# A change to a kernel

A Trainium2 kernel in raw Bass for eight cores. Each change is traced through the code before it is run; then its result is given, and at the end why.

## The inputs

From the reference program:

~~~python
D_MODEL = 1024
BATCH = 16
SEQ = 256
DEPTH = 2
DEC_BATCH = 4
DEC_SEQ = 1024
PAST_LEN = 512
GRID_W = 64
HEAD_DIM = 64
N_Q_HEADS = D_MODEL // 128
N_KV_HEADS = 2
GROUP = N_Q_HEADS // N_KV_HEADS
WINDOW = 128
ATTN_BLOCK = 128
ROPE_THETA = 10000.0
ROPE_AXIS_DIM = HEAD_DIM // 2
LRU_WIDTH = D_MODEL // 2
LRU_BLOCKS = 8
LRU_BLOCK_DIM = LRU_WIDTH // LRU_BLOCKS
LRU_CONV = 4
LRU_C = 8.0
CONF_WIDTH = D_MODEL // 2
CONF_CONV = 31
N_BRANCH = 3
BRANCH_WIDTH = D_MODEL // 2
Q_WIDTH = N_Q_HEADS * HEAD_DIM
KV_WIDTH = N_KV_HEADS * HEAD_DIM
IN_WIDTH = Q_WIDTH + 2 * KV_WIDTH + LRU_WIDTH + 2 * CONF_WIDTH
IN_SPLITS = (Q_WIDTH, Q_WIDTH + KV_WIDTH, Q_WIDTH + 2 * KV_WIDTH, Q_WIDTH + 2 * KV_WIDTH + LRU_WIDTH)
D_FF = 2816
FFN_CONV = 3
N_MOD = 6
ALPHA = (2 * DEPTH) ** 0.25
BETA = (8 * DEPTH) ** -0.25
LN_EPS = 1e-5
NEG_INF = -1e30
def setup_inputs(seed: int = 0) -> dict:
    key = jax.random.key(seed)
    ks = iter(jax.random.split(key, 48))
    f32 = jnp.float32
    def nrm(shape, scale):
        return jax.random.normal(next(ks), shape, f32) * scale
    u = jax.random.uniform(next(ks), (DEPTH, 2, LRU_WIDTH), f32, 0.9, 0.999)
    a_base = u ** (1.0 / LRU_C)
    lru_lambda = jnp.log(a_base) - jnp.log1p(-a_base)
    D = D_MODEL
    return {
        'x_prompt': nrm((BATCH, SEQ, D), 1.0),
        'x_sample': nrm((DEC_BATCH, DEC_SEQ, D), 1.0),
        'cache_k': nrm((DEC_BATCH, DEPTH, PAST_LEN, N_KV_HEADS, HEAD_DIM), 1.0),
        'cache_v': nrm((DEC_BATCH, DEPTH, PAST_LEN, N_KV_HEADS, HEAD_DIM), 1.0),
        'state_lru': nrm((DEC_BATCH, DEPTH, 2, LRU_WIDTH), 0.5),
        'c': nrm((DEC_BATCH, D), 1.0),
        'c_ctx': nrm((D,), 1.0),
        'w_mod': nrm((DEPTH, D, N_MOD * D), 0.5 * D ** -0.5),
        'b_mod': nrm((DEPTH, N_MOD * D), 0.01),
        'w_in': nrm((DEPTH, D, IN_WIDTH), D ** -0.5),
        'attn_sink': nrm((DEPTH, N_Q_HEADS), 1.0),
        'lru_conv_w': nrm((DEPTH, LRU_CONV, LRU_WIDTH), LRU_CONV ** -0.5),
        'lru_conv_b': nrm((DEPTH, LRU_WIDTH), 0.02),
        'lru_wa': nrm((DEPTH, 2, LRU_BLOCKS, LRU_BLOCK_DIM, LRU_BLOCK_DIM), LRU_BLOCK_DIM ** -0.5),
        'lru_ba': nrm((DEPTH, 2, LRU_WIDTH), 0.02),
        'lru_wx': nrm((DEPTH, 2, LRU_BLOCKS, LRU_BLOCK_DIM, LRU_BLOCK_DIM), LRU_BLOCK_DIM ** -0.5),
        'lru_bx': nrm((DEPTH, 2, LRU_WIDTH), 0.02),
        'lru_lambda': lru_lambda,
        'conf_dw_w': nrm((DEPTH, CONF_CONV, CONF_WIDTH), CONF_CONV ** -0.5),
        'conf_dw_b': nrm((DEPTH, CONF_WIDTH), 0.02),
        'conf_ln_g': 1.0 + nrm((DEPTH, CONF_WIDTH), 0.02),
        'conf_ln_b': nrm((DEPTH, CONF_WIDTH), 0.02),
        'w_branch': nrm((DEPTH, N_BRANCH, BRANCH_WIDTH, D), BRANCH_WIDTH ** -0.5),
        'w_merge': nrm((DEPTH, D, N_BRANCH * D), D ** -0.5),
        'b_merge': nrm((DEPTH, N_BRANCH * D), 0.02),
        'w_out': nrm((DEPTH, D, D), BETA * D ** -0.5),
        'ln1_g': 1.0 + nrm((DEPTH, D), 0.02),
        'ln1_b': nrm((DEPTH, D), 0.02),
        'ffn_w_up': nrm((DEPTH, D, 2 * D_FF), D ** -0.5),
        'ffn_conv_w': nrm((DEPTH, FFN_CONV, 2 * D_FF), FFN_CONV ** -0.5),
        'ffn_conv_b': nrm((DEPTH, 2 * D_FF), 0.02),
        'ffn_w_down': nrm((DEPTH, D_FF, D), BETA * D_FF ** -0.5),
        'ln2_g': 1.0 + nrm((DEPTH, D), 0.02),
        'ln2_b': nrm((DEPTH, D), 0.02),
    }
~~~

## The kernel

This version passes the check below. Parts that the changes do not touch are left out, as marked.

~~~python
from contextlib import ExitStack
import itertools
import numpy as np
import concourse.bass as bass
import concourse.mybir as mybir
from concourse.bass_utils import run_bass_kernel_spmd
F32 = mybir.dt.float32
BF16 = mybir.dt.bfloat16
AF = mybir.ActivationFunctionType
ALU = mybir.AluOpType
D = 1024
T = 1024
DEPTH = 2
NSEG = 4
SEG = 256
# ... lines 16 to 94 left out
        self.ins = ins
    def then_inc(self, sig, event):
        sig.mark(event)
        if self.ins is not None:
            self.ins.then_inc(sig.sem, sig.step)
class Lane:
# ... lines 101 to 103 left out
    def wait_ge(self, sig, event):
        if self.e is None:
            return
        v = sig.value[event]
        if self.seen.get(sig, 0) < v:
            self.e.wait_ge(sig.sem, v)
            self.seen[sig] = v
# ... lines 111 to 114 left out
    def activation(self, out, in_, func, **kw):
        return Ins(self.e and self.e.activation(out=out, in_=in_, func=func, **kw))
    def tensor_tensor(self, out, in0, in1, op):
        return Ins(self.e and self.e.tensor_tensor(out=out, in0=in0, in1=in1, op=op))
    def tensor_scalar(self, out, in0, scalar1, op0, scalar2=0.0, op1=ALU.add):
        return Ins(self.e and self.e.tensor_scalar(out=out, in0=in0, scalar1=scalar1, scalar2=scalar2, op0=op0, op1=op1))
    def scalar_tensor_tensor(self, out, in0, scalar, in1, op0, op1):
        return Ins(self.e and self.e.scalar_tensor_tensor(out=out, in0=in0, scalar=scalar, in1=in1, op0=op0, op1=op1))
    def tensor_tensor_scan(self, out, data0, data1, initial, op0, op1):
        return Ins(self.e and self.e.tensor_tensor_scan(out=out, data0=data0, data1=data1, initial=initial, op0=op0, op1=op1))
    def tensor_copy(self, out, in_):
        return Ins(self.e and self.e.tensor_copy(out=out, in_=in_))
# ... lines 127 to 154 left out
        before = self.held.get(b)
# ... lines 156 to 158 left out
def build_program():
    nc = bass.Bass("TRN2", target_bir_lowering=False)
# ... lines 161 to 172 left out
    flag_d = din("flag", [128, 1])
# ... lines 174 to 196 left out
    flag = sb("flag", [128, 1], F32)
    ctxb = sb("ctxb", [128, 1], F32)
    h0t = sb("h0t", [128, DEPTH * 8], F32)
# ... lines 200 to 208 left out
    lruw = sb("lruw", [128, 16, 128], BF16)
    lrudg = sb("lrudg", [128, 16, 128], BF16)
    esink = sb("esink", [128, DEPTH, 8], F32)
    fin = sb("fin", [128, 32], F32)
    fint = sb("fint", [32, 128], F32)
    fcwf = sb("fcwf", [128, DEPTH, 2, 2, NFF], F32)
    attnT = sb("attnT", [128, 4, T], BF16)
    lruT = sb("lruT", [128, 4, T], BF16)
    confT = sb("confT", [128, 4, T], BF16)
    xbpad2 = sb("xbpad", [128, 4 * NSEG * XBP], BF16)
    xbpad = xbpad2[:, :].rearrange("p (c s t) -> p c s t", c=4, s=NSEG)
    upad2 = sb("upad", [128, 4 * NSEG * UPP], BF16)
    u4 = upad2[:, :].rearrange("p (g s t) -> p g s t", g=4, s=NSEG)
    u4f = upad2[:, :].rearrange("p (g t) -> p g t", g=4)
    confT2 = confT[:, :, :].rearrange("p c t -> p (c t)")
    URAW = [confT2[:, i * NSEG * UPP:(i + 1) * NSEG * UPP] for i in range(2)]
    urows = [u.rearrange("p (s t) -> p s t", s=NSEG) for u in URAW]
    SBYTES = 60 * 1024
    arena = sb("arena", [128, SBYTES // 4], F32)
    arena_b = arena[:].bitcast(BF16)
    psum = es.enter_context(nc.psum_tensor("ps", [128, 8, 512], F32))
    def shaped(ap, free):
        if len(free) == 1:
            return ap
        if len(free) == 2:
            return ap.rearrange("p (a b) -> p a b", a=free[0])
        if len(free) == 3:
            return ap.rearrange("p (a b c) -> p a b c", a=free[0], b=free[1])
        return ap.rearrange("p (a b c d) -> p a b c d", a=free[0], b=free[1], c=free[2])
    def af32(off, shape):
        n = int(np.prod(shape[1:]))
        return shaped(arena[0:shape[0], off // 4:off // 4 + n], shape[1:])
    def abf(off, shape):
        n = int(np.prod(shape[1:]))
# ... lines 243 to 248 stand in the diff
        return slice(th * 512, (th + 1) * 512)
    def V(l, name, col=0, n=1):
        o = _VOFF[name] + col
        return vecs[:, l, o:o + n]
    XIN = [af32(i * 4096, [128, 1024]) for i in range(8)]
    qT = abf(0, [128, 4, T])
    kT = abf(8192, [128, 2, T])
    ckT = abf(12288, [128, 2, 512])
    NPT = 6
    pt = [abf(16384 + i * 2048, [128, 2, 512]) for i in range(NPT)]
    kraw = af32(16384, [128, T])
    vraw = af32(20480, [128, T])
    vaug = abf(28672, [128, 4, 8, 128])
    cvaug = abf(36864, [128, 4, 4, 128])
    ktok = af32(40960, [128, 8, 128])
    vtok = af32(45056, [128, 8, 128])
    ckf = af32(49152, [128, 4, 128])
    cksf = af32(51200, [128, 4, 128])
    rsh = (af32(14336, [128, 512]), af32(55296, [128, 512]))
    rt1 = (af32(53248, [128, 512]), af32(57344, [128, 512]))
    rd = af32(57344, [128, 512])
    ob = af32(59392, [128, 512])
    xl = [af32(i * 4096, [128, T]) for i in range(2)]
    xlb = abf(8192, [128, T])
    w4 = [abf(10240, [128, 32, 32]), confT2[:, 2 * NSEG * UPP:2 * NSEG * UPP + 1024].rearrange("p (a b) -> p a b", a=32)]
    Ib = [[af32(12288 + (2 * i + d) * 4096, [128, T]) for d in range(2)] for i in range(2)]
    Ab = [af32(28672 + d * 4096, [128, T]) for d in range(2)]
    Sb = [af32(36864 + d * 4096, [128, T]) for d in range(2)]
    cvo = af32(45056, [128, 4, T])
    mergeT = abf(0, [128, 8, T])
    s01 = af32(16384, [128, 2, 2, 512])
    s2 = af32(24576, [128, 4, 512])
    m01 = af32(32768, [128, 4, 512])
# ... lines 282 to 294 left out
    def gTc(c):
        if c < 4:
            return lruT[:, c, :]
# ... lines 298 to 325 left out
    ld = {n: sig("ld_" + n, 16) for n in ("ident", "vecs", "cond", "flag", "h0", "ropec", "ropes", "mask", "lruw", "stk")}
# ... lines 327 to 335 left out
    grp = sig("grp")
    pv_done = sig("pv_done")
    ln_sum = sig("ln_sum")
    by_act = sig("by_act")
# ... lines 340 to 356 left out
    uh_ok = sig("uh_ok")
    xl_ok = sig("xl_ok")
    xlb_ok = sig("xlb_ok")
# ... lines 360 to 362 left out
    root_ok = sig("root_ok")
    ix_ok = sig("ix_ok")
    b_ok = sig("b_ok")
    edge_ok = sig("edge_ok")
    scan_ok = sig("scan_ok")
    fin_ok = sig("fin_ok")
    lru_ok = sig("lru_ok")
    lru_last = sig("lru_last")
# ... lines 371 to 384 left out
    banks = Banks()
# ... lines 386 to 388 left out
    def PG(group):
        return psum[:, banks.of[group], :]
    def PG2(group):
        b = banks.of[group]
# ... lines 393 to 403 left out
    NT = len(att_tiles)
# ... lines 405 to 409 left out
    def pe_bank(pe, group, b):
        before = banks.take(group, b)
        if before in by_act.value:
            pe.wait_ge(by_act, before)
        if before in by_dve.value:
            pe.wait_ge(by_dve, before)
        return PB(b)
    def pe_pair_at(pe, group, b0):
        for b in (b0, b0 + 1):
            before = banks.held.get(b)
# ... lines 420 to 423 left out
            banks.held[b] = group
        banks.of[group] = b0
# ... lines 426 to 446 left out
    def pe_win(pe, l, cname, ths=(0, 1), turn=banks.turn):
# ... lines 448 to 458 left out
    def pe_attn_in(pe, l):
        for th in range(2):
            for cname in WIN_CHUNKS[:10]:
                pe_win(pe, l, cname, (th,), banks.turn8)
        for name, raw in (("k", kraw), ("v", vraw)):
            for th in range(2):
                pe.wait_ge(by_act, ("win", l, "kA" if name == "k" else "v", th))
                ps = pe_bank(pe, ("tok", l, name, th), banks.turn8())
# ... lines 467 to 470 left out
        for vi, (sig_, src) in enumerate(((ck_in, ckf), (cks_in, cksf))):
            pe.wait_ge(sig_, l)
            ps = pe_bank(pe, ("ck", l, vi), banks.turn8())
# ... lines 474 to 476 left out
    def pe_scores(pe, l, gi):
        c, th, ti, ntl, (kind, kb, jl, jh) = att_tiles[gi]
        g = c // 2
        pe.wait_ge(rot_ok, (l, "q%d" % c, th))
        ps = pe_pair_at(pe, ("S", l, gi), 2 * (gi % 2))
# ... lines 482 to 487 left out
                                start=True, stop=True)
        else:
            pe.wait_ge(rot_ok, (l, "kA", 1))
            pe.wait_ge(ld["mask"], 0)
            n = (jh - jl + 1) * 128
            mo = MASK_OFF[(th, kb)]
            for e_ in range(2):
                pe.matmul(ps[:, e_, 0:n], kT[own[e_], ver[e_], kb * 128:(kb + 1) * 128], qT[own[e_], c, jl * 128:(jh + 1) * 128],
                          start=True, stop=False)
            for e_ in range(2):
                ins = pe.matmul(ps[:, e_, 0:n], identb[:], maskb[:, mo:mo + n], start=False, stop=True)
        ins.then_inc(grp, ("S", l, gi))
    def pe_values(pe, l, gi):
        c, th, ti, ntl, (kind, kb, jl, jh) = att_tiles[gi]
        g = c // 2
        if kind == "ctx":
            pe.wait_ge(ones_ok, (l, "ctx", 1))
            pe.wait_ge(cv_in, l)
            q0, q1 = 0, 512
        else:
            pe.wait_ge(vaug_ok, (l, 1))
            q0, q1 = jl * 128 - th * 512, (jh + 1) * 128 - th * 512
        pe.wait_ge(by_act, ("S", l, gi))
        for e_ in range(2):
            group = ("O", l, c, th, e_)
            if ti == 0:
                pe_bank(pe, group, 4 + (2 * (c * 2 + th) + e_) % 3)
            vv = cvaug[:, g * 2 + e_, kb, :] if kind == "ctx" else vaug[:, g * 2 + e_, kb, :]
            ins = pe.matmul(PG(group)[:, q0:q1], vv, pt[gi % NPT][:, e_, 0:q1 - q0], start=(ti == 0), stop=(ti == ntl - 1))
            ins.then_inc(pv_done, (l, gi, e_))
    def pe_attn(pe, l):
        for gi in range(NT + LAG):
            if gi < NT:
                pe_scores(pe, l, gi)
# ... lines 522 to 527 stand in the diff
        return pe_pair_at(pe, group, 2 * banks.turn3())
    def pe_local_conv(pe, l, c):
        ps = pe_pair(pe, ("lc", l, c))
        pe.wait_ge(xbh_ok, l)
        pe.wait_ge(pads, (l, "xb", 1))
        pe.wait_ge(lrudg_ok, l)
        for th in range(2):
            for k in range(4):
                ins = pe.matmul(ps[:, th, :], lrudg[:, k * 4 + c, :], xbpad[:, c, 2 * th:2 * th + 2, k:k + SEG],
                                start=(k == 0), stop=(k == 3))
# ... lines 538 to 544 stand in the diff
                ins = pe.matmul(ps[:, th, :], lruw[:, (d * 2 + gt) * 4 + c, :], xlb[:, tsl(th)], start=True, stop=True)
            ins.then_inc(grp, ("gt", l, c, d, gt))
    def pe_glu_in(pe, l, c):
        j = 3 + c // 2
        wv = pe_weights(pe, ("win", l, j))
        for i, name in enumerate(("a", "g")):
            off = (c % 2) * 256 + i * 128
            ps = pe_pair(pe, (name, l, c))
            for th in range(2):
                for kc in range(8):
                    ins = pe.matmul(ps[:, th, :], wv[:, kc, off:off + 128], hT[:, kc, tsl(th)], start=(kc == 0), stop=(kc == 7))
            ins.then_inc(grp, (name, l, c))
        w_end[wpos[("win", l, j)]] = ("g", l, c)
    def pe_conv(pe, l, c, b0=None):
        if b0 is None:
            ps = pe_pair(pe, ("cc", l, c))
        else:
            ps = pe_pair_at(pe, ("cc", l, c), b0)
        pe.wait_ge(w4_ok, (l, c))
        pe.wait_ge(u4_in, (l, c, 3, 3))
        pe.wait_ge(pads, (l, "u4", 0))
        for th in range(2):
            for q in range(8):
                for g in range(4):
                    ins = pe.matmul(ps[32 * g:32 * g + 32, th, :], w4[c % 2][:, g * 8 + q, :],
# ... lines 570 to 585 stand in the diff
                pe_bank(pe, ("cln", l, q), q)
            pe.wait_ge(consts, "ones")
        pe.wait_ge(ln_dve, (l, "c", "copy", c))
        pe.wait_ge(ln_act, (l, "c", "sq", c))
        for th in range(2):
            pe.matmul(PG(("cln", l, th)), onesb[:, :], ccv[:, c % 2, tsl(th)], start=(c == 0), stop=(c == 3))
            ins = pe.matmul(PG(("cln", l, 2 + th)), onesb[:, :], csq[:, c % 2, tsl(th)], start=(c == 0), stop=(c == 3))
        ins.then_inc(ln_sum, (l, "c", c))
    def pe_gate_in(pe, l, it, bank):
        n, th = it // 2, it % 2
        wg = pe_weights(pe, ("mg", l, n))
        for b in range(3):
            ps = pe_bank(pe, ("G", l, it, b), bank())
            for kc in range(8):
                ins = pe.matmul(ps, wg[:, b * 8 + kc, :], hT[:, kc, tsl(th)], start=(kc == 0), stop=(kc == 7))
            ins.then_inc(grp, ("G", l, it, b))
        w_end[wpos[("mg", l, n)]] = ("G", l, n * 2 + 1, 2)
    def pe_branch(pe, l, it, b, bank):
        n, th = it // 2, it % 2
        wb = pe_weights(pe, ("br", l, n))
        if b == 0:
            pe.wait_ge(attn_ok, (l, 3, 1))
        elif b == 1:
            pe.wait_ge(lru_ok, (l, 2))
            pe.wait_ge(lru_last, l)
        else:
            pe.wait_ge(conf_ok, (l, 3))
        src = (attnT, lruT, confT)[b]
        ps = pe_bank(pe, ("P", l, it, b), bank())
        for kc in range(4):
            ins = pe.matmul(ps, wb[:, 4 * b + kc, :], src[:, kc, tsl(th)], start=(kc == 0), stop=(kc == 3))
        ins.then_inc(grp, ("P", l, it, b))
        w_end[wpos[("br", l, n)]] = ("P", l, n * 2 + 1, 2)
    def pe_merge(pe, l):
# ... lines 620 to 627 left out
        pe_conv(pe, l, 3, 4)
# ... lines 629 to 639 left out
        banks.i = 0
        for it in range(4):
            pe_branch(pe, l, it, 2, banks.turn8)
        for it in range(4, 16):
            pe_gate_in(pe, l, it, banks.turn8)
            for b in range(3):
                pe_branch(pe, l, it, b, banks.turn8)
# ... lines 647 to 683 left out
    def pe_ffn(pe, l):
# ... lines 685 to 692 left out
        banks.i = 0
# ... lines 694 to 729 left out
    def pe_program(pe):
        banks.again()
        for tb in range(8):
            for half in range(2):
                pe.wait_ge(ld["ident"], 0)
                pe.wait_ge(xin_in[tb], 0)
                ps = pe_bank(pe, ("xt", tb, half), banks.turn())
# ... lines 737 to 753 left out
    def act_squares(act, l, tag, kind, th, n):
# ... lines 755 to 759 left out
        act.activation(cv2[:, idx % 3, :], xT[:, n, tsl(th)], AF.Copy).then_inc(ln_act, (l, tag, "copy", idx))
    def act_mean(act, l, tag, th):
# ... lines 762 to 764 left out
        act.activation(mean2[:, th, :], ps, AF.Copy, scale=1.0 / D).then_inc(by_act, ("ln", l, tag, th, 0))
# ... lines 766 to 784 left out
    def act_yt(act, tb):
        act.wait_ge(grp, ("yt", tb, 0))
        act.activation(YT[tb][:, 0:512], PG(("yt", tb, 0)), AF.Copy).then_inc(by_act, ("yt", tb, 0))
# ... lines 788 to 822 left out
    def act_attn_in(act, l, th):
        act.wait_ge(grp, ("win", l, "kA", th))
        act.activation(kraw[:, tsl(th)], PG(("win", l, "kA", th)), AF.Copy).then_inc(by_act, ("win", l, "kA", th))
        act.wait_ge(grp, ("win", l, "v", th))
        act.activation(vraw[:, tsl(th)], PG(("win", l, "v", th)), AF.Copy).then_inc(by_act, ("win", l, "v", th))
        for c in range(4):
            group = ("win", l, "xb%d" % c, th)
            act.wait_ge(grp, group)
            act.activation(xbpad[:, c, 2 * th:2 * th + 2, 2:2 + SEG], halves(PG(group)), AF.Copy).then_inc(by_act, group)
    def act_attn(act, l):
        for th in range(2):
            act_attn_in(act, l, th)
        for name, tok in (("k", ktok), ("v", vtok)):
            for th in range(2):
                group = ("tok", l, name, th)
                act.wait_ge(grp, group)
                act.activation(tok[:, th * 4:(th + 1) * 4, :], PG(group).rearrange("p (q t) -> p q t", q=4),
                               AF.Copy).then_inc(by_act, group)
        for vi in range(2):
            act.wait_ge(grp, ("ck", l, vi))
            act.activation(ckT[:, vi, :], PG(("ck", l, vi)), AF.Copy).then_inc(by_act, ("ck", l, vi))
        for gi in range(NT):
            kind, kb, jl, jh = att_tiles[gi][4]
            act.wait_ge(grp, ("S", l, gi))
            if gi >= NPT:
                act.wait_ge(pv_done, (l, gi - NPT, 1))
            ps = PG2(("S", l, gi))
            if kind == "ctx":
                act.wait_ge(consts, "ctxb")
                act.activation(pt[gi % NPT], ps, AF.Exp, scale=0.125, bias=ctxb[:, 0:1]).then_inc(by_act, ("S", l, gi))
            else:
                n = (jh - jl + 1) * 128
                act.activation(pt[gi % NPT][:, :, 0:n], ps[:, :, 0:n], AF.Exp, scale=0.125).then_inc(by_act, ("S", l, gi))
    def act_xl(act, l, c):
        act.wait_ge(grp, ("lc", l, c))
        if c >= 2:
            act.wait_ge(ix_ok, (l, c - 2, 1))
        act.activation(two(xl[c % 2]), PG2(("lc", l, c)), AF.Identity, bias=V(l, "lcb", c, 1)).then_inc(by_act, ("lc", l, c))
    def act_lru_gates(act, l, c):
        act.wait_ge(pre_dve, "half")
        for d, gt in GATES:
            group, o = ("gt", l, c, d, gt), 16 + gt * 8 + d * 4 + c
            act.wait_ge(grp, group)
            if gt == 0:
                if c > 0:
                    act.wait_ge(b_ok, (l, c - 1, d))
                dst = Sb[d]
            else:
                if c >= 2:
                    act.wait_ge(lru_ok, (l, c - 2))
                dst = Ib[c % 2][d]
            act.activation(two(dst), PG2(group), AF.Tanh, bias=derl[:, l, o:o + 1], scale=0.5).then_inc(by_act, group)
    def act_decay(act, l, c):
        act.wait_ge(pre_dve, "lam")
        for d in range(2):
            clh = derl[:, l, d * 4 + c:d * 4 + c + 1]
            act.wait_ge(by_act, ("gt", l, c, d, 0))
            if c > 0:
                act.wait_ge(scan_ok, (l, c - 1, d))
            act.activation(Ab[d], Sb[d], AF.Exp, bias=clh, scale=clh).then_inc(exp_ok, (l, c, d))
    def act_glu_gate(act, l, c):
        act.wait_ge(grp, ("g", l, c))
        act.activation(two(cvo[:, c, :]), PG2(("g", l, c)), AF.Tanh, scale=0.5).then_inc(by_act, ("g", l, c))
    def act_root(act, l, c):
        for d in range(2):
            act.wait_ge(sqr_ok, (l, c, d))
            act.activation(Sb[d], Sb[d], AF.Sqrt, bias=0.25, scale=-0.25).then_inc(root_ok, (l, c, d))
    def act_conv_out(act, l, c):
        act.wait_ge(grp, ("cc", l, c))
        act.activation(two(cvo[:, c, :]), PG2(("cc", l, c)), AF.Identity, bias=V(l, "cb", c, 1)).then_inc(by_act, ("cc", l, c))
    def act_lru(act, l):
# ... lines 894 to 906 stand in the diff
        act.wait_ge(by_act, ("cc", l, c))
        act.wait_ge(lru_ok, (l, 2))
        if c >= 2:
            act.wait_ge(ln_sum, (l, "c", c - 2))
        act.activation(csq[:, c % 2, :], cvo[:, c, :], AF.Square).then_inc(ln_act, (l, "c", "sq", c))
    def act_gate(act, l, it):
        n = it // 2
        for b in range(3):
            act.wait_ge(grp, ("G", l, it, b))
            if b < 2:
                if it >= 2:
                    act.wait_ge(by_dve, ("P", l, it - 2, b))
                dst = s01[:, it % 2, b, :]
            else:
                if it >= 4:
                    act.wait_ge(by_dve, ("P", l, it - 4, 2))
                dst = s2[:, it % 4, :]
            act.activation(dst, PG(("G", l, it, b)), AF.Tanh, bias=hbm[:, l, b * 8 + n:b * 8 + n + 1],
                           scale=0.5).then_inc(by_act, ("G", l, it, b))
    def act_merge(act, l):
        inv = 1.0 / 512
        act_conf_square(act, l, 0)
        act_conf_square(act, l, 1)
        act.wait_ge(lru_last, l)
        act_gate(act, l, 0)
        act_conf_square(act, l, 2)
        act_gate(act, l, 1)
        act_conv_out(act, l, 3)
        act_conf_square(act, l, 3)
        for th in range(2):
            ps = PG(("cln", l, th))
            act.wait_ge(ln_sum, (l, "c", 3))
            act.activation(crstd[:, tsl(th)], ps, AF.Square, scale=inv).then_inc(ln_act, (l, "c", "msq", th))
            act.activation(cmean[:, tsl(th)], ps, AF.Copy, scale=inv).then_inc(by_act, ("cln", l, th))
# ... lines 941 to 953 left out
        act.activation(fint[:, :], PG(("fin", l))[0:32, 0:128], AF.Copy).then_inc(by_act, ("fin", l))
# ... lines 955 to 975 left out
    def act_program(act):
        act.wait_ge(ld["ident"], 0)
        act.activation(identb[:], ident[:], AF.Copy).then_inc(identb_ok, 0)
# ... lines 979 to 982 left out
        for tb in range(8):
            act.wait_ge(grp, ("xt", tb, 0))
            act.activation(xT[:, 0:4, tb * 128:(tb + 1) * 128], PG(("xt", tb, 0)).rearrange("p (q t) -> p q t", q=4),
                           AF.Copy).then_inc(by_act, ("xt", tb, 0))
# ... lines 987 to 996 left out
    def dve_mod_a(dve, l):
        dve.wait_ge(grp, ("mod", l, 3))
        dve.tensor_tensor(modT[:, l, 0:16], PB(MODB)[:, 0:16], V(l, "bmod", 0, 16), ALU.add).then_inc(by_dve, ("mod", l, "A"))
        dve.wait_ge(by_dve, ("mod", l, "A"))
        dve.tensor_scalar(der[:, 0:8], modT[:, l, 8:16], 1.0, ALU.add).then_inc(mod_ok, (l, "A"))
        if l > 0:
            dve.wait_ge(mod_ok, (l, "A"))
            dve.tensor_tensor(gb[:, 0, 0, :], der[:, 0:8], V(l - 1, "l2g", 0, 8), ALU.mult)
            dve.tensor_tensor(gb[:, 0, 1, :], der[:, 0:8], V(l - 1, "l2b", 0, 8), ALU.mult).then_inc(mod_ok, (l, "bs"))
            dve.wait_ge(mod_ok, (l, "bs"))
            dve.tensor_tensor(gb[:, 0, 1, :], gb[:, 0, 1, :], modT[:, l, 0:8], ALU.add).then_inc(mod_ok, (l, "gb"))
    def dve_mod_b(dve, l):
        dve.wait_ge(grp, ("mod", l, 11))
        dve.tensor_tensor(modT[:, l, 16:48], PB(MODB)[:, 16:48], V(l, "bmod", 16, 32), ALU.add).then_inc(by_dve, ("mod", l, "B"))
        dve.wait_ge(by_dve, ("mod", l, "B"))
        dve.tensor_scalar(der[:, 8:16], modT[:, l, 16:24], 0.5 / ALPHA, ALU.mult)
        dve.tensor_scalar(der[:, 24:32], modT[:, l, 40:48], 1.0 / ALPHA, ALU.mult)
        dve.tensor_scalar(der[:, 16:24], modT[:, l, 32:40], 1.0, ALU.add).then_inc(mod_ok, (l, "sc2"))
        dve.wait_ge(mod_ok, (l, "sc2"))
        dve.tensor_tensor(gb[:, 1, 0, :], der[:, 16:24], V(l, "l1g", 0, 8), ALU.mult)
        dve.tensor_tensor(gb[:, 1, 1, :], der[:, 16:24], V(l, "l1b", 0, 8), ALU.mult).then_inc(mod_ok, (l, "bs2"))
        dve.wait_ge(mod_ok, (l, "bs2"))
        dve.tensor_tensor(gb[:, 1, 1, :], gb[:, 1, 1, :], modT[:, l, 24:32], ALU.add).then_inc(mod_ok, (l, "B"))
    def dve_prepare(dve):
        for l in range(DEPTH):
            dve.wait_ge(pre_act, (l, "exp"))
            dve.tensor_scalar(derl[:, l, 8:16], derl[:, l, 8:16], 1.0, ALU.add).then_inc(pre_dve, (l, "plus"))
        for l in range(DEPTH):
            dve.tensor_scalar(derl[:, l, 16:32], V(l, "lba", 0, 16), 0.5, ALU.mult)
            dve.tensor_scalar(hbm[:, l, :], V(l, "bm", 0, 24), 0.5, ALU.mult).then_inc(pre_dve, "half")
            for k in range(2):
                for hv in range(2):
                    dve.tensor_scalar(fcwf[:, l, k, hv, :], V(l, "fcw", 88 * k + 22 * hv, NFF), flag[:, 0:1],
                                      ALU.mult).then_inc(pre_dve, "fcwf")
        for l in range(DEPTH):
            dve.wait_ge(pre_act, (l, "log"))
            dve.tensor_scalar(derl[:, l, 0:8], derl[:, l, 0:8], -4.0, ALU.mult).then_inc(pre_dve, "lam")
    def dve_rope(dve, l, name, th):
# ... lines 1035 to 1043 left out
        dve.tensor_tensor(t1, src, ropec[:, tsl(th)], ALU.mult).then_inc(by_dve, group)
        dve.wait_ge(rope_ok, (l, name, th, "shuffle"))
        dve.tensor_tensor(sh, sh, ropes[:, tsl(th)], ALU.mult).then_inc(rope_ok, (l, name, th, "sin"))
        dve.wait_ge(by_dve, group)
        dve.wait_ge(rope_ok, (l, name, th, "sin"))
        if name == "kA":
            dve.tensor_tensor(kT[0:64, 1, tsl(th)], t1[64:128, :], sh[64:128, :], ALU.add)
            dve.tensor_tensor(kT[64:128, 1, tsl(th)], t1[0:64, :], sh[0:64, :], ALU.add)
            dve.tensor_tensor(kT[:, 0, tsl(th)], t1, sh, ALU.add).then_inc(rot_ok, (l, name, th))
        else:
            dve.tensor_tensor(qT[:, int(name[1]), tsl(th)], t1, sh, ALU.add).then_inc(rot_ok, (l, name, th))
        dve.wait_ge(rot_ok, (l, name, th))
    def dve_attn(dve, l):
        dve.wait_ge(ld["ropec"], 0)
        dve.wait_ge(ld["ropes"], 0)
        for th in range(2):
            for name in ("kA", "q0", "q1", "q2", "q3"):
                dve_rope(dve, l, name, th)
        dve.wait_ge(ld["flag"], 0)
        dve.wait_ge(by_act, ("win", l, "xb3", 1))
        dve.tensor_scalar(xbpad[:, :, 1:4, 0:2], xbpad[:, :, 0:3, SEG:SEG + 2], flag[:, 0:1], ALU.mult)
        dve.tensor_scalar(xbpad[:, :, 0:3, SEG + 2:SEG + 3], xbpad[:, :, 1:4, 2:3], flag[:, 0:1], ALU.mult).then_inc(xbh_ok, l)
        gi = -1
        for c in range(4):
            for th in range(2):
                gi += 4 + len(band_tiles(th))
                dve.wait_ge(pre_act, (l, "sink"))
                if (c, th) != (0, 0):
                    dve.wait_ge(attn_ok, (l, c if th else c - 1, 1 - th))
                for e_ in range(2):
                    group = ("O", l, c, th, e_)
                    own = slice(e_ * 64, e_ * 64 + 64)
                    oth = slice(64 - e_ * 64, 128 - e_ * 64)
                    ps = PG(group)
                    dve.wait_ge(pv_done, (l, gi, e_))
                    dve.tensor_scalar(rd[own, :], ps[oth, :], esink[own, l, 2 * c + e_:2 * c + e_ + 1], ALU.add).then_inc(rd_ok, (l, c, th, e_))
                    dve.tensor_copy(ob[own, :], ps[own, :]).then_inc(by_dve, group)
                dve.wait_ge(rd_ok, (l, c, th, 1))
                dve.reciprocal(rd, rd).then_inc(rd_ok, (l, c, th, 2))
                dve.wait_ge(rd_ok, (l, c, th, 2))
                dve.wait_ge(by_dve, ("O", l, c, th, 1))
# ... lines 1085 to 1093 stand in the diff
            dve.scalar_tensor_tensor(Ib[c % 2][d], Ib[c % 2][d], 1.0, xl[c % 2], ALU.add, ALU.mult).then_inc(ix_ok, (l, c, d))
    def dve_glu(dve, l, c):
        u = urows[c % 2]
        dve.wait_ge(pads, (l, "u", 3))
        if c >= 2:
            dve.wait_ge(u4_in, (l, c - 2, 3, 3))
        dve.wait_ge(by_act, ("g", l, c))
# ... lines 1101 to 1141 stand in the diff
        if c >= 2:
            dve.wait_ge(ln_sum, (l, "c", c - 2))
        dve.tensor_copy(ccv[:, c % 2, :], cvo[:, c, :]).then_inc(ln_dve, (l, "c", "copy", c))
    def dve_conf_var(dve, l):
        for th in range(2):
            r_ = crstd[:, tsl(th)]
            dve.wait_ge(ln_act, (l, "c", "msq", th))
            dve.scalar_tensor_tensor(r_, PG(("cln", l, 2 + th)), 1.0 / 512, r_, ALU.mult,
                                     ALU.subtract).then_inc(by_dve, ("cln", l, 2 + th))
            dve.wait_ge(by_dve, ("cln", l, 2 + th))
            dve.tensor_scalar(r_, r_, 0.0, ALU.max, LN_EPS, ALU.add).then_inc(ln_dve, (l, "c", "var", th))
    def dve_conf_centre(dve, l, c):
        dve.wait_ge(by_act, ("cln", l, 1))
        dve.wait_ge(ln_act, (l, "c", "sq", c))
        dve.tensor_tensor(cvo[:, c, :], cvo[:, c, :], cmean, ALU.subtract).then_inc(ln_dve, (l, "c", "sub", c))
    def dve_conf_scale(dve, l, c):
        dve.wait_ge(ln_act, (l, "c", "rstd"))
        dve.wait_ge(ln_dve, (l, "c", "sub", c))
        dve.tensor_tensor(cvo[:, c, :], cvo[:, c, :], crstd, ALU.mult).then_inc(ln_dve, (l, "c", "norm", c))
    def dve_gated(dve, l, it, b):
        gate = s2[:, it % 4, :] if b == 2 else s01[:, it % 2, b, :]
        if b == 0:
            dst = m01[:, it % 4, :]
        elif b == 1:
            dst = mtmp[:, it % 2, :]
        else:
            dst = s2[:, it % 4, :]
        dve.wait_ge(grp, ("P", l, it, b))
        dve.wait_ge(by_act, ("G", l, it, b))
        if b == 2:
            dve.scalar_tensor_tensor(dst, gate, 1.0, PG(("P", l, it, b)), ALU.add, ALU.mult).then_inc(m2_ok, (l, it))
            dve.wait_ge(m2_ok, (l, it))
            dve.wait_ge(m01_ok, (l, it))
            dve.tensor_tensor(mergeT[:, it // 2, tsl(it % 2)], m01[:, it % 4, :], dst, ALU.add).then_inc(by_dve, ("P", l, it, 2))
        else:
            dve.scalar_tensor_tensor(dst, gate, 1.0, PG(("P", l, it, b)), ALU.add, ALU.mult).then_inc(by_dve, ("P", l, it, b))
        if b == 1:
            dve.wait_ge(by_dve, ("P", l, it, 1))
            dve.tensor_tensor(m01[:, it % 4, :], m01[:, it % 4, :], dst, ALU.add).then_inc(m01_ok, (l, it))
# ... lines 1181 to 1205 left out
    def dve_residual(dve, l, kind, gcol, n, th):
# ... lines 1207 to 1212 left out
        dve.scalar_tensor_tensor(xT[:, n, tsl(th)], PG((kind, l, n, th)), der[:, gcol + n:gcol + n + 1],
                                 xT[:, n, tsl(th)], ALU.mult, ALU.add).then_inc(by_dve, (kind, l, n, th))
    def dve_var(dve, l, tag, th):
        r_ = rstd2[:, th, :]
        dve.wait_ge(ln_act, (l, tag, "msq", th))
        dve.scalar_tensor_tensor(r_, PG(("ln", l, tag, th, 1)), 1.0 / D, r_, ALU.mult,
                                 ALU.subtract).then_inc(by_dve, ("ln", l, tag, th, 1))
        dve.wait_ge(by_dve, ("ln", l, tag, th, 1))
        dve.tensor_scalar(r_, r_, 0.0, ALU.max, EPS_F, ALU.add).then_inc(ln_dve, (l, tag, "var", th))
# ... lines 1222 to 1226 left out
    def dve_scale(dve, l, tag, th, c):
# ... lines 1228 to 1230 left out
        dve.tensor_tensor(z, z, rstd2[:, th, :], ALU.mult).then_inc(ln_dve, (l, tag, "z", th, c))
# ... lines 1232 to 1248 left out
                    dve_yt(dve, tb)
        dve_var(dve, l, tag, 1)
        for c in range(3):
            dve_centre(dve, l, tag, 1, c)
        for c in range(8):
            dve_scale(dve, l, tag, 1, c)
            if c + 3 < 8:
                dve_centre(dve, l, tag, 1, c + 3)
    def dve_ffn(dve, l):
        dve.wait_ge(pre_dve, "fcwf")
        for i in range(NFF + 1):
            if i < NFF:
                for hv in range(2):
                    group, o = ("up", l, i, hv), 22 * hv + i
                    y, ps = segs(taps[hv][:, i % 2, :]), PGS(group)
                    dve.wait_ge(centre, (l, i, hv))
                    dve.scalar_tensor_tensor(y[:, :, 1:SEG], ps[:, :, 0:SEG - 1], V(l, "fcw", o, 1), y[:, :, 1:SEG], ALU.mult, ALU.add)
                    dve.scalar_tensor_tensor(y[:, 1:4, 0:1], ps[:, 0:3, SEG - 1:SEG], fcwf[:, l, 0, hv, i:i + 1], y[:, 1:4, 0:1],
                                             ALU.mult, ALU.add).then_inc(vtap, (l, i, hv, 0))
                    dve.wait_ge(vtap, (l, i, hv, 0))
                    dve.scalar_tensor_tensor(y[:, 0:3, SEG - 1:SEG], ps[:, 1:4, 0:1], fcwf[:, l, 1, hv, i:i + 1], y[:, 0:3, SEG - 1:SEG],
                                             ALU.mult, ALU.add)
                    dve.scalar_tensor_tensor(y[:, :, 0:SEG - 1], ps[:, :, 1:SEG], V(l, "fcw", 88 + o, 1), y[:, :, 0:SEG - 1],
                                             ALU.mult, ALU.add).then_inc(by_dve, group)
    def dve_program(dve):
        dve.memset(onesb[:], 1.0).then_inc(consts, "ones")
        dve.wait_ge(ld["flag"], 0)
        dve.tensor_scalar(ctxb[:], flag[:], -1.0, ALU.add, -NEGM, ALU.mult).then_inc(consts, "ctxb")
        dve.wait_ge(ld["vecs"], 0)
        dve_prepare(dve)
        for tb in range(8):
            dve.wait_ge(grp, ("xt", tb, 1))
            dve.tensor_copy(xT[:, 4:8, tb * 128:(tb + 1) * 128],
                            PG(("xt", tb, 1)).rearrange("p (q t) -> p q t", q=4)).then_inc(by_dve, ("xt", tb, 1))
# ... lines 1283 to 1289 stand in the diff
            dve_ffn(dve, l)
            dve_proj_ln(dve, l, "dn", 24, "2")
        for tb in range(4, 8):
            dve_yt(dve, tb)
    def pool_weights(pool, upto):
        while pool.tile <= min(upto, len(wtiles) - 1):
            i = pool.tile
            if i >= NSLOT:
                pool.wait_ge(grp, w_end.get(i - NSLOT))
            (kind, l, j), kc, ncols, off = wtiles[i]
            pool.dma_start(slot_view(i % NSLOT, kc, ncols), weight_source(kind, l, j, kc, ncols, off)).then_inc(w_in[i % NSLOT], i)
            pool.tile = i + 1
    def pool_use(pool, name, ahead=NSLOT - 1):
        pool_weights(pool, wpos[name] + ahead)
    def pool_taps(pool, l, c):
        if c == 0:
            pool.wait_ge(pv_done, (l, NT - 1, 1))
            pool.wait_ge(ld["stk"], 0)
        if c >= 2:
            pool.wait_ge(grp, ("cc", l, c - 2))
        eye, taps_ = bass.broadcast_tensor_aps(stk[:, :].rearrange("p (a b) -> p a b", a=1),
                                               V(l, "cw", 32 * c, 32).rearrange("p (a b) -> p a b", b=1))
        pool.tensor_tensor(w4[c % 2], eye, taps_, ALU.mult).then_inc(w4_ok, (l, c))
    def pool_squares(pool, l, c):
        for d in range(2):
            pool.wait_ge(exp_ok, (l, c, d))
            pool.tensor_tensor(Sb[d], Ab[d], Ab[d], ALU.mult).then_inc(sqr_ok, (l, c, d))
    def pool_sum(pool, l, c):
        pool.wait_ge(scan_ok, (l, c, 1))
        pool.wait_ge(fin_ok, (l, c))
        pool.tensor_tensor(lruT[:, c, :], Ib[c % 2][0], Ib[c % 2][1], ALU.add).then_inc(lru_ok, (l, c))
    def pool_lru(pool, l):
        more = l + 1 < DEPTH
        pool_use(pool, ("win", l, 3))
# ... lines 1324 to 1342 left out
    def pool_program(pool):
# ... lines 1344 to 1352 left out
        for l in range(DEPTH):
# ... lines 1354 to 1362 left out
            pool.memset(xbpad[:, :, 3, SEG + 2:SEG + 3], 0.0).then_inc(pads, (l, "xb", 1))
            for i in range(2):
                pool.memset(urows[i][:, 0, 0:15], 0.0).then_inc(pads, (l, "u", 2 * i))
                pool.memset(urows[i][:, 3, SEG + 15:SEG + 30], 0.0).then_inc(pads, (l, "u", 2 * i + 1))
            pool.memset(u4f[:, :, NSEG * UPP - 3:NSEG * UPP], 0.0).then_inc(pads, (l, "u4", 0))
            for i in range(16):
                ins = pool.tensor_scalar(lrudg[:, i, :], identb[:], V(l, "lcw", i, 1), ALU.mult)
# ... lines 1370 to 1392 left out
            for c in range(NFF):
# ... lines 1394 to 1400 left out
                pool.tensor_tensor(gTc(c), vt[:, c % 2, :], gl[:, c % 2, :], ALU.mult).then_inc(gate_ok, (l, c))
            for n in range(4, 8):
                pool_use(pool, ("dn", l, n))
    def sp_program(sp):
# ... lines 1405 to 1407 left out
        sp.dma_start(flag[:], flag_d).then_inc(ld["flag"], 0)
        sp.dma_start(h0t[:], h0_d).then_inc(ld["h0"], 0)
# ... lines 1410 to 1412 left out
        for l in range(DEPTH):
# ... lines 1414 to 1421 left out
            for c in range(4):
                sp.wait_ge(uh_ok, (l, c))
# ... lines 1424 to 1517 left out
def _prep_shared(inp):
# ... lines 1519 to 1570 left out
    for l in range(DEPTH):
        for d in range(2):
            for gt, nm in enumerate(("lru_wa", "lru_wx")):
                wsrc = f(inp[nm])[l, d]
                for c in range(4):
                    i = (d * 2 + gt) * 4 + c
# ... lines 1577 to 1589 left out
def make_in_maps(inp):
# ... lines 1591 to 1603 left out
    for core in range(8):
        m = dict(sh)
        if core < 4:
# ... lines 1607 to 1616 left out
            m["flag"] = np.ones((128, 1), np.float32)
            m["ropec"], m["ropes"], m["maskb"] = rc_s, rs_s, mk_s
        else:
# ... lines 1620 to 1625 left out
            m["flag"] = np.zeros((128, 1), np.float32)
# ... lines 1627 to 1642 left out
    for core in range(8):
# ... lines 1644 to 1655 left out
~~~

## The check

Each version is built for the chip and then run in the instruction-level simulator with its race detector on. The run must end, and the outputs must be finite and agree with the reference within bounds. A version can fail by a data race, a semaphore race, a deadlock, NaN or inf, wrong values, a read of memory that it has not written, or a refusal by the build. The simulator fills memory that was never written with NaN and refuses most reads of bytes that still belong to an earlier tile.

## Change 1, to the kernel above

~~~diff
--- before.py
+++ after.py
@@ -243,6 +243,8 @@
         return shaped(arena_b[0:shape[0], off // 2:off // 2 + n], shape[1:])
     def halves(ap):
         return ap.rearrange("p (s t) -> p s t", s=2)
+    def by_flag(ap):
+        return bass.broadcast_tensor_aps(ap, flag[:, 0:1].rearrange("p (a b) -> p a b", a=1))
     def segs(ap):
         return ap.rearrange("p (s t) -> p s t", s=NSEG)
     def tsl(th):
@@ -522,6 +524,8 @@
                 c, th, ti = att_tiles[gi][:3]
                 if ti % 2 == 1:
                     pe_mod(pe, l, 4 + 2 * c + th, (ti // 2,))
+            if gi == NT:
+                pe_local_conv(pe, l, 0)
             if gi >= LAG:
                 pe_values(pe, l, gi - LAG)
     def pe_pair(pe, group):
@@ -538,7 +542,7 @@
         ins.then_inc(grp, ("lc", l, c))
     def pe_gates(pe, l, c):
         pe.wait_ge(ld["lruw"], l)
-        pe.wait_ge(xlb_ok, (l, c))
+        pe.wait_ge(xlb_ok if c else xl_ok, (l, c))
         for d, gt in GATES:
             ps = pe_pair(pe, ("gt", l, c, d, gt))
             for th in range(2):
@@ -570,16 +574,15 @@
                                     u4[:, g, 2 * th:2 * th + 2, 4 * q:4 * q + SEG], start=(q == 0), stop=(q == 7))
         ins.then_inc(grp, ("cc", l, c))
     def pe_lru(pe, l):
-        pe_local_conv(pe, l, 0)
         for c in range(4):
             pe_gates(pe, l, c)
-            pe_glu_in(pe, l, c)
             if c < 3:
                 pe_local_conv(pe, l, c + 1)
+            pe_glu_in(pe, l, c)
+            if c > 0:
+                pe_conv(pe, l, c - 1)
             if l + 1 < DEPTH:
                 pe_mod(pe, l + 1, c)
-            if c > 0:
-                pe_conv(pe, l, c - 1)
     def pe_conf_sums(pe, l, c):
         if c == 0:
             for q in range(4):
@@ -894,13 +897,15 @@
         act.wait_ge(st_k, l)
         act.wait_ge(st_v, l)
         act_xl(act, l, 0)
+        act.wait_ge(by_act, ("lc", l, 0))
+        act.activation(xlb, xl[0], AF.Copy).then_inc(xl_ok, (l, 0))
         for c in range(4):
             act_lru_gates(act, l, c)
             act_decay(act, l, c)
-            act_glu_gate(act, l, c)
             if c < 3:
                 act_xl(act, l, c + 1)
             act_root(act, l, c)
+            act_glu_gate(act, l, c)
             if c > 0:
                 act_conv_out(act, l, c - 1)
     def act_conf_square(act, l, c):
@@ -1085,9 +1090,8 @@
                 dve.tensor_tensor(attnT[:, c, tsl(th)], ob, rd, ALU.mult).then_inc(attn_ok, (l, c, th))
     def dve_xlb(dve, l, c):
         dve.wait_ge(by_act, ("lc", l, c))
-        if c > 0:
-            dve.wait_ge(grp, ("gt", l, c - 1, 1, 0))
-        dve.tensor_copy(xlb, xl[c % 2]).then_inc(xlb_ok, (l, c))
+        dve.wait_ge(grp, ("gt", l, c - 1, 1, 0))
+        dve.scalar_tensor_tensor(xlb, xl[c % 2], 1.0, xl[c % 2], ALU.mult, ALU.max).then_inc(xlb_ok, (l, c))
     def dve_input(dve, l, c):
         for d in range(2):
             dve.wait_ge(by_act, ("gt", l, c, d, 1))
@@ -1101,41 +1105,46 @@
         dve.scalar_tensor_tensor(u[:, :, 15:15 + SEG], segs(cvo[:, c, :]), 1.0, PGS(("a", l, c)), ALU.add,
                                  ALU.mult).then_inc(by_dve, ("a", l, c))
         dve.wait_ge(by_dve, ("a", l, c))
-        dve.tensor_scalar(u[:, 1:4, 0:15], u[:, 0:3, SEG:SEG + 15], flag[:, 0:1], ALU.mult)
-        dve.tensor_scalar(u[:, 0:3, SEG + 15:SEG + 30], u[:, 1:4, 15:30], flag[:, 0:1], ALU.mult).then_inc(uh_ok, (l, c))
-    def dve_scans(dve, l, c):
-        for d in range(2):
-            a, i_ = Ab[d], Ib[c % 2][d]
-            dve.wait_ge(root_ok, (l, c, d))
-            dve.wait_ge(ix_ok, (l, c, d))
-            dve.tensor_tensor(i_, Sb[d], i_, ALU.mult).then_inc(b_ok, (l, c, d))
-            edge = segs(a)[:, 1:4, 0:1] if d == 0 else segs(a)[:, 0:3, SEG - 1:SEG]
-            dve.tensor_scalar(edge, edge, flag[:, 0:1], ALU.mult).then_inc(edge_ok, (l, c, d))
-            dve.wait_ge(b_ok, (l, c, d))
-            dve.wait_ge(edge_ok, (l, c, d))
-            init = h0t[:, l * 8 + d * 4 + c:l * 8 + d * 4 + c + 1]
-            if d == 0:
-                dve.tensor_tensor_scan(i_, a, i_, init, ALU.mult, ALU.add).then_inc(scan_ok, (l, c, d))
-            else:
-                dve.tensor_tensor_scan(i_[:, ::-1], a[:, ::-1], i_[:, ::-1], init, ALU.mult, ALU.add).then_inc(scan_ok, (l, c, d))
+        dve.tensor_tensor(u[:, 1:4, 0:15], *by_flag(u[:, 0:3, SEG:SEG + 15]), ALU.mult)
+        dve.tensor_tensor(u[:, 0:3, SEG + 15:SEG + 30], *by_flag(u[:, 1:4, 15:30]), ALU.mult).then_inc(uh_ok, (l, c))
+    def dve_scan(dve, l, c, d):
+        a, i_ = Ab[d], Ib[c % 2][d]
+        dve.wait_ge(root_ok, (l, c, d))
+        dve.wait_ge(ix_ok, (l, c, d))
+        dve.tensor_tensor(i_, Sb[d], i_, ALU.mult).then_inc(b_ok, (l, c, d))
+        edge = segs(a)[:, 1:4, 0:1] if d == 0 else segs(a)[:, 0:3, SEG - 1:SEG]
+        dve.tensor_tensor(edge, *by_flag(edge), ALU.mult).then_inc(edge_ok, (l, c, d))
+        dve.wait_ge(b_ok, (l, c, d))
+        dve.wait_ge(edge_ok, (l, c, d))
+        init = h0t[:, l * 8 + d * 4 + c:l * 8 + d * 4 + c + 1]
+        if d == 0:
+            dve.tensor_tensor_scan(i_, a, i_, init, ALU.mult, ALU.add).then_inc(scan_ok, (l, c, d))
+        else:
+            dve.tensor_tensor_scan(i_[:, ::-1], a[:, ::-1], i_[:, ::-1], init, ALU.mult, ALU.add).then_inc(scan_ok, (l, c, d))
+    def dve_final(dve, l, c):
         for d in range(2):
             fv = fin[:, :].rearrange("p (s x) -> p s x", s=NSEG)[:, :, d * 4 + c:d * 4 + c + 1]
             last = slice(SEG - 1, SEG) if d == 0 else slice(0, 1)
+            h = segs(Ib[c % 2][d])[:, :, last]
             dve.wait_ge(scan_ok, (l, c, d))
-            ins = dve.tensor_copy(fv, segs(Ib[c % 2][d])[:, :, last])
+            ins = dve.scalar_tensor_tensor(fv, h, 1.0, h, ALU.mult, ALU.max)
         ins.then_inc(fin_ok, (l, c))
     def dve_lru(dve, l):
         dve.wait_ge(ld["h0"], 0)
         if l > 0:
             dve.wait_ge(grp, ("fin", l - 1))
-        dve_xlb(dve, l, 0)
         for c in range(4):
             dve_input(dve, l, c)
-            dve_glu(dve, l, c)
+            if c == 0:
+                dve_mod_b(dve, l)
             if c < 3:
                 dve_xlb(dve, l, c + 1)
-            dve_scans(dve, l, c)
-        dve.tensor_tensor(lruT[:, 3, :], Ib[1][0], Ib[1][1], ALU.add).then_inc(lru_last, l)
+            dve_scan(dve, l, c, 0)
+            dve_glu(dve, l, c)
+            dve_scan(dve, l, c, 1)
+            if c == 3:
+                dve.tensor_tensor(lruT[:, 3, :], Ib[1][0], Ib[1][1], ALU.add).then_inc(lru_last, l)
+            dve_final(dve, l, c)
     def dve_conf_copy(dve, l, c):
         dve.wait_ge(by_act, ("cc", l, c))
         dve.wait_ge(lru_ok, (l, 2))
@@ -1283,7 +1292,6 @@
         dve_mod_a(dve, 0)
         for l in range(DEPTH):
             dve_attn(dve, l)
-            dve_mod_b(dve, l)
             dve_lru(dve, l)
             dve_merge(dve, l)
             dve_proj_ln(dve, l, "out", 8, "1")
~~~

### Trace

1. Hunks in order.
   - `by_flag` is added; it broadcasts `flag[:, 0:1]` against a 3-D view.
   - `pe_attn` issues `pe_local_conv(pe, l, 0)` at `gi == NT`, using a PSUM pair and reading xbpad and lrudg.
   - `pe_gates` waits `xl_ok` for c = 0.
   - `pe_lru` becomes gates(c), lc(c+1), glu(c), conv(c-1), mod(l+1, c).
   - `act_lru` gains an ACT copy xl[0] to xlb; `act_glu_gate` moves behind `act_root`.
   - `dve_xlb` loses its c = 0 case and becomes a max of x with itself.
   - `dve_glu` and the edge scaling use `tensor_tensor` with `by_flag`.
   - `dve_scans` is split into `dve_scan(c, d)` and `dve_final`.
   - `dve_lru` is reordered; `dve_mod_b` moves into it; the lruT[:, 3] add moves between scan(3, 1) and `dve_final(3)`.

2. `by_flag`. Who writes flag? SP loads it, and DVE has waited `ld["flag"]` before `ctxb` and again in `dve_attn`. Shapes: `u[:, 1:4, 0:15]` is [128, 3, 15], the edge is [128, 3, 1], and flag is [128, 1, 1]. Both inputs lie in SBUF and start at partition 0, so the Trainium skill's different-quadrant hazard (VectorE) does not arise. In `dve_glu` the first product writes u columns 0:15 of segments 1..3 and the second writes SEG+15:SEG+30; their sources lie inside 15:SEG+15, written by the instruction whose `by_dve ("a", l, c)` is waited for. Closed.

3. Early local convolution. `xbh_ok` is incremented by DVE after the rope and before the O loop, so PE does not wait on work behind itself. The pads and lrudg memsets stand near the head of the Pool layer. The pair is `2 * banks.turn3()`: base 0, 2 or 4 if it counts three pairs. Bases 0 and 2 hold the last S groups, whose release comes from ACT's Exp. Base 4 would meet bank 4 + 15 % 3 = 4, held by ("O", l, 3, 1, 1), whose last value matmul is still behind this point. Can `turn3` give 2 here? The counter, `LAG` and `pe_pair_at`'s body are in left-out lines; nothing printed decides it, so no claim is made.

4. xl[0] and xlb overlay: xl[0] is bytes 0..4096 (qT chunks 0 and 1), xlb is 8192..10240 (kT). ACT writes both after `grp ("lc", l, 0)`. The scores that read qT and kT were issued before that convolution; the skill's TensorE page says matmuls complete in program order. pt, at 16384 to 28672, is touched by Ib only after the gate matmuls, which follow all value matmuls. No overlap is left open.

5. xlb for c = 0: `act.wait_ge(by_act, ("lc", l, 0))` precedes the copy, which increments `xl_ok`; PE waits on that. DVE's write for c = 1 waits `grp ("gt", l, 0, 1, 0)`, which follows gate matmuls that themselves follow the copy. `dve_input(0)` reads xl[0] after a `by_act` gate value later than lc 0's increment. act_xl(2) rewrites xl[0] behind `ix_ok (l, 0, 1)`. These are ordered.

6. Deadlock over pairs in `pe_lru`, one trip at c = 1: gt x4, lc(2), a(1), g(1), cc(0). With three pairs, lc takes the second gate's pair, a the third's, g the fourth's, cc lc(2)'s. ACT frees the gates, then xl(2), then waits for Pool's squares in root, then glu gate, then conv_out(0). cc(0) also needs `u4_in` of c = 0, fed by `uh_ok (l, 0)` from DVE's earlier glu. DVE at c = 1 runs input, xlb(2), scan d 0 (root_ok from ACT before the glu gate), glu (needs ACT's glu gate), scan d 1. The next gate pair waits for a(1), freed by that glu. At c = 0 there is no cc, and at c = 3 no lc. No cycle appears in the printed lines.

7. `dve_mod_b` now runs after `dve_input(l, 0)`. Its matmuls are in `pe_attn`. In layer 0, PE's first later use of MODB is `pe_mod(l + 1, 0)`, after glu_in(0). Whether it waits `by_dve ("mod", l, "B")` is in left-out lines; the group event exists. DVE reaches mod_b needing only gates of c = 0, so no cycle from its side.

8. The split scans, d = 0 at c = 3. `tensor_tensor(i_, Sb, i_)` increments b_ok, the edge product increments edge_ok, both are waited for, then `tensor_tensor_scan(i_, a, i_, ...)` writes Ib[1][0] and increments scan_ok (3, 0). Then glu(3) and scan(3, 1), which writes `i_[:, ::-1]` of Ib[1][1], bytes 24576..28672, and increments scan_ok (3, 1).

9. What stands between that scan and its readers? For c < 3 the readers are `dve_final`, with `dve.wait_ge(scan_ok, (l, c, d))`, and `pool_sum`, with waits on `scan_ok` and `fin_ok`. For c = 3 the next line is:
   `dve.tensor_tensor(lruT[:, 3, :], Ib[1][0], Ib[1][1], ALU.add).then_inc(lru_last, l)`.
   In the removed code the add followed the whole loop, hence followed the `wait_ge(scan_ok, (l, 3, d))` lines for both d. Now `dve_final(3)`, which carries those waits, comes after the add.

10. Does another wait cover it? The last waits DVE makes before the scan are b_ok (3, 1) and edge_ok (3, 1), both of instructions preceding the scan. The printed `Lane.tensor_tensor` and `tensor_tensor_scan` only forward the call. So the add reads Ib[1][1] with no wait on its writer. Is queue order enough? The Trainium skill's VectorE page says that the pipeline drain does not make a same-engine read-after-write safe without a semaphore; it measured stale tails. The reversed scan writes element 0 last, while the add reads element 0 first. The pair is therefore unordered in each layer, on every build.

11. Remaining: `dve_final` uses max of h with itself, legal with SBUF operands, and `fin_ok` keeps its place for Pool. The lruT[:, 3] write has its PE reader behind `lru_last`, but that signal reports the add, not that its input was complete.

12. Weighing: steps 2, 4, 5 and 6 close, and the bank question of step 3 stays undecided by printed lines. The missing wait of step 9 is fixed by program text and needs no particular timing for a race detector to see two unordered accesses to Ib[1][1]. The forecast is a data race between the scan of c = 3, d = 1 and the add into lruT[:, 3].

Verdict before the run: it fails with a data race (chance of passing: 5 in 100).

### Result

The version failed with a data race.

~~~text
RaceCondition: Single-core race (core 0)
READ(sb_arena) without proper synchronization with prior op WRITE(sb_arena) which is DVE instruction #182, but this READ is only synchronized with DVE instructions through #181.
Prior Instruction I-9872 : DVE TensorScalarPtr out=[dt.float32@sb_arena_set+7167:[[15360, 128], [-1, 1024]]] in=[dt.float32@sb_arena_set+9215:[[15360, 128], [-1, 1024]], dt.float32@sb_h0t_set+7:[[16, 128], [1, 1]], dt.float32@sb_arena_set+7167:[[15360, 128], [-1, 1024]]] op0=AluOpType.mult reverse0=False op1=AluOpType.add reverse1=False apply_transpose=False is_tensor_scalar_addr=False is_scalar_tensor_tensor=True is_tensor_tensor_scan=True negate_second_output=False  update:S[scan_ok]++1
Current Instruction I-9873 : DVE TensorTensor out=[dt.bfloat16@sb_lruT_set+3072:[[4096, 128], [1, 1024]]] in=[dt.float32@sb_arena_set+5120:[[15360, 128], [1, 1024]], dt.float32@sb_arena_set+6144:[[15360, 128], [1, 1024]]] op=AluOpType.add  update:S[lru_last]++1
~~~

## Trying a fix

Step 9 found it. I-9872, DVE #182, is the reversed scan of layer 0, c = 3, d = 1 (`h0t`+7); I-9873 adds `Ib[1][1]` (+6144), synchronized only through #181. Putting `dve_final` first supplies the wait, and also keeps its reads ahead of `lru_last`, which a wait alone would not.

~~~diff
--- before.py
+++ after.py
@@ -1143,7 +1143,7 @@
             dve_glu(dve, l, c)
             dve_scan(dve, l, c, 1)
+            dve_final(dve, l, c)
             if c == 3:
                 dve.tensor_tensor(lruT[:, 3, :], Ib[1][0], Ib[1][1], ALU.add).then_inc(lru_last, l)
-            dve_final(dve, l, c)
     def dve_conf_copy(dve, l, c):
         dve.wait_ge(by_act, ("cc", l, c))
~~~

`dve_final` waits for both scans of c = 3 before the add. `lru_last` again follows the final-state reads, so ACT's `s2[:, 0, :]`, at byte 24576 over `Ib[1][1]`, cannot overwrite them early. No count or buffer changes. The first race lies late in layer 0's LRU phase, so most of the reordering there has run; the merge, layer 1 and left-out bank bookkeeping remain the risk. Chance of passing: 86 in 100.

The patched version deadlocked.

~~~text
DeadlockException: Deadlock detected!
simulate(): machine quiescent with 5 timeline(s) still parked — deadlock:
  Core 0: PE waits for DVE, DVE waits for PE.
  Core 0: PE is stuck at I-4927 (EventSemaphore, just after kernel.py:112): by_dve (Sem140) is 195 and must be >= 197. DVE I-10776 (TensorCopy, kernel.py:126) would add 1, but comes 2 instructions after I-10774, where DVE is stuck; 144 more instructions would add to it.
  Core 0: DVE is stuck at I-10774 (EventSemaphore, just before kernel.py:120): pv_done (Sem137) is 278 and must be >= 287. PE I-4939 (Matmult, kernel.py:112) would add 1, but comes 12 instructions after I-4927, where PE is stuck; 9 more instructions would add to it.
[cut]
~~~

### A second try, on top of the first

The first race is gone; a deadlock it hid now shows in layer 1. DVE's `pv_done` 287 is the second-last count, (1, `NT` - 1, 0). PE stands at 278, `LAG` tiles short: at `gi == NT`, in the early `pe_local_conv(pe, l, 0)`. PE needs `by_dve` 197, two above 195: the `tensor_copy` releases of ("O", 1, 3, 1, 0) and ("O", 1, 3, 1, 1). The latter holds bank 4 + 15 % 3 = 4, so `turn3` gave base 4, left open in step 3. DVE cannot copy before the value matmuls behind PE's wait. The early call is at fault. Its pair must avoid banks 4 to 6; bases 0 and 2 hold only score groups, freed by Exp. Folding the same turn modulo 2 supplies that and leaves the counter's later turns unchanged.

~~~diff
--- before.py
+++ after.py
@@ -532,5 +532,5 @@
         return pe_pair_at(pe, group, 2 * banks.turn3())
     def pe_local_conv(pe, l, c):
-        ps = pe_pair(pe, ("lc", l, c))
+        ps = pe_pair(pe, ("lc", l, c)) if c else pe_pair_at(pe, ("lc", l, c), 2 * (banks.turn3() % 2))
         pe.wait_ge(xbh_ok, l)
         pe.wait_ge(pads, (l, "xb", 1))
~~~

ACT's last Exp waits for `pv_done` of tile `NT` - 7, which is covered when PE stands at `NT` - 1 - `LAG`, so bases 0 and 2 come free. Turns 0 and 1 keep their bases, so layer 0 should run as before; turn 2 moves to base 0. The first gate may then reuse that pair, freed by `act_xl`, on which it depends anyway. The rest of layer 1 has not run and is the remaining risk. Chance of passing: 86 in 100.

The patched version passed the check.

The pass confirms both repairs together, not on a chip. They cure the race and the deadlock, giving up the add ahead of `dve_final` and making base 4 unavailable to the early convolution. Whether ACT could otherwise overwrite `dve_final`'s reads rests on left-out lines.

## Why change 1 failed

The race turns on the rule that step 10 cites: the drain between two Vector instructions does not make a read-after-write safe without a semaphore. Stale reads of this kind were measured on trn2, so a chip may be exposed too; this pair itself was not run there. Before the change, the loop that closed `dve_scans` waited for both scans, and the add came after it.

The deadlock turns on another rule: a queue must not wait for a release that depends on its own later instructions. The O banks are released by DVE only after their last value matmuls, and at `gi == NT` PE still has `LAG` tiles of those to issue. Before the change, `pe_local_conv(pe, l, 0)` stood in `pe_lru`, behind all value matmuls, so any pair was safe there.

The trace in hindsight. Steps 9 and 10 decided the first run: they named the add, the scan and the moved waits. Step 3 named the bank 4 hazard but left it open because `turn3`, `LAG` and `pe_pair_at` are left out. The second run settled it: the unmodified turn was harmful in layer 1, while the first run had passed that point in layer 0. A forecast could have counted the open question as a second way to fail.

One detail of step 3 is wrong: lrudg is written by `pool.tensor_scalar(lrudg[:, i, :], ...)`, not by a memset, which does not change the forecast. Step 7 also rested on left-out `pe_mod` lines; the patched version keeps `dve_mod_b` in the new place, and it passed.

To carry over. When a loop that ended in semaphore waits is split or moved, list each later reader on the same Vector queue that relied on those waits, and check that it still has a wait on its producer's completion. When work that takes a PSUM bank is issued earlier, check for every layer that the bank's release does not depend on instructions now behind it in the same queue.
